# A change to a kernel

A Trainium2 kernel in raw Bass. Each change is traced through the code before it is run; then its result is given, and at the end why.

## The inputs

From the reference program:

~~~python
D_MODEL = 1024
BATCH = 1
SEQ = 512
DEPTH = 1
ATTN_HEADS = 8
ATTN_KV_HEADS = 2
HEAD_DIM = 64
ATTN_WIDTH = ATTN_HEADS * HEAD_DIM
WINDOW = 128
ATTN_BLOCK = 128
N_BUCKETS = 32
MAX_DISTANCE = 128
SSD_HEADS = 8
SSD_HEAD_DIM = 64
SSD_INNER = SSD_HEADS * SSD_HEAD_DIM
SSD_STATE = 128
SSD_GROUPS = 2
SSD_CONV = 4
SSD_CHUNK = 128
MIX_WIDTH = ATTN_WIDTH + SSD_INNER
PEER_HEADS = 8
N_KEYS = 128
N_EXPERTS = N_KEYS * N_KEYS
PEER_KEY_DIM = 256
PEER_HALF = PEER_KEY_DIM // 2
PEER_TOPK = 16
PEER_BLOCK = 128
EPS = 1e-6
KV_COLS = ATTN_KV_HEADS * HEAD_DIM
XBC_COLS = SSD_INNER + 2 * SSD_GROUPS * SSD_STATE
OFF_K = ATTN_WIDTH
OFF_V = OFF_K + KV_COLS
OFF_Z = OFF_V + KV_COLS
OFF_XBC = OFF_Z + SSD_INNER
OFF_DT = OFF_XBC + XBC_COLS
IN_COLS = OFF_DT + SSD_HEADS
kernel_name = 'hymba_swa_ssd_peer_block'
_drawn_inputs = setup_inputs
def setup_inputs(seed: int = 0) -> dict:
    key = jax.random.key(seed)
    ks = jax.random.split(key, 20)
    f32 = jnp.float32
    nrm = lambda k, shape, scale: (jax.random.normal(k, shape, f32) * scale)
    dt0 = jnp.exp(jax.random.uniform(ks[5], (DEPTH, SSD_HEADS), f32)
                  * (math.log(0.1) - math.log(0.001)) + math.log(0.001))
    return {
        'x': nrm(ks[0], (BATCH, SEQ, D_MODEL), 1.0),
        'norm_mix': 1.0 + nrm(ks[1], (DEPTH, D_MODEL), 0.05),
        'w_in': nrm(ks[2], (DEPTH, D_MODEL, IN_COLS), D_MODEL ** -0.5),
        'conv_w': nrm(ks[3], (DEPTH, SSD_CONV, XBC_COLS), SSD_CONV ** -0.5),
        'conv_b': nrm(ks[4], (DEPTH, XBC_COLS), 0.02),
        'dt_bias': dt0 + jnp.log(-jnp.expm1(-dt0)),
        'a_log': jnp.log(jax.random.uniform(ks[6], (DEPTH, SSD_HEADS), f32, 1.0, 16.0)),
        'd_skip': 1.0 + nrm(ks[7], (DEPTH, SSD_HEADS), 0.1),
        'ssd_norm_w': 1.0 + nrm(ks[8], (DEPTH, SSD_INNER), 0.05),
        'attn_sinks': nrm(ks[9], (DEPTH, ATTN_HEADS), 1.0),
        'w_out': nrm(ks[10], (DEPTH, MIX_WIDTH, D_MODEL), MIX_WIDTH ** -0.5),
        'rel_bias': nrm(ks[11], (N_BUCKETS, ATTN_HEADS), 0.5),
        'norm_ffn': 1.0 + nrm(ks[12], (DEPTH, D_MODEL), 0.05),
        'w_query': nrm(ks[13], (DEPTH, D_MODEL, PEER_HEADS * PEER_KEY_DIM), D_MODEL ** -0.5),
        'sub_keys1': nrm(ks[14], (DEPTH, N_KEYS, PEER_HALF), PEER_HALF ** -0.5),
        'sub_keys2': nrm(ks[15], (DEPTH, N_KEYS, PEER_HALF), PEER_HALF ** -0.5),
        'expert_down': nrm(ks[16], (DEPTH, N_EXPERTS, D_MODEL), D_MODEL ** -0.5),
        'expert_up': nrm(ks[17], (DEPTH, N_EXPERTS, D_MODEL), PEER_HEADS ** -0.5),
        'norm_final': 1.0 + nrm(ks[18], (D_MODEL,), 0.05),
    }
def setup_inputs(seed=0):
    import zlib
    import numpy as np
    out = dict(_drawn_inputs(seed))
    spreads = {}
    factors = {'attn_sinks': 3.907}
    for name, (base, spread) in spreads.items():
        noise = np.random.default_rng([zlib.crc32(name.encode()), seed]).standard_normal(out[name].shape)
        drawn = base * np.exp(spread * noise) if base else spread * noise
        out[name] = __import__('jax').numpy.asarray(drawn.astype(out[name].dtype))
    for name, factor in factors.items():
        out[name] = (out[name] * factor).astype(out[name].dtype)
    return out
~~~

## The kernel

This version passes the check below. Parts that the changes do not touch are left out, as marked.

~~~python
import itertools
import math
from contextlib import ExitStack
import numpy as np
import concourse.bass as bass
from concourse import mybir
ALU = mybir.AluOpType
ACT = mybir.ActivationFunctionType
AX = mybir.AxisListType
F32 = mybir.dt.float32
I32 = mybir.dt.int32
U32 = mybir.dt.uint32
P = 128
D = 1024
KT = D // P
SEQ = 512
NT = SEQ // P
HEADS, KV_HEADS, HD = 8, 2, 64
WINDOW = 128
N_BUCKETS, MAX_DISTANCE = 32, 128
SH, SP, SN, SG = 8, 64, 128, 2
SR = SH // SG
CONV = 4
XBC = SH * SP + 2 * SG * SN
NXB = XBC // P
PH, NK, TOPK = 8, 128, 16
SLOTS = PH * TOPK
NS = 4 * SLOTS
NQ = 4 * PH
EPS = 1e-6
NEG = -1e30
LOWEST = -3.0e38
LW = 3 * P
RING = 5
VW = P + SH
S_VD = NXB
S_K = NXB + 1
S_Q = NXB + 2
STEPS = NXB + 6
NBLK = NXB + 9
HEAD_ORDER = (0, 1, 4, 5, 2, 3, 6, 7)
RING_E = 10
OUT_HEADS = 3
SHARE = 4
def steps_through(n):
    return n + 1 if n < NXB else n + 2
def ring_slot(n):
    return n % RING if n <= NXB + 4 else (3, 0, 1, 2)[n - NXB - 5]
LAST_IN_RING = [max((i for i in range(n) if ring_slot(i) == ring_slot(n)), default=None) for n in range(NBLK)]
LOADS_IN_RING = [1 + sum(ring_slot(i) == ring_slot(n) for i in range(n)) for n in range(NBLK)]
def by_dve(s):
    return s < OUT_HEADS * TOPK and s % SHARE == SHARE - 1
DVE_DONE = list(itertools.accumulate(int(by_dve(s)) for s in range(NS)))
PE_DONE = [s + 1 - DVE_DONE[s] for s in range(NS)]
GROUPS = []
# ... lines 56 to 58 left out
N_BEFORE = {s0: i for i, (s0, _) in enumerate(itertools.chain(*GROUPS))}
GROUP_OF = [i for i, (_, _n) in enumerate(itertools.chain(*GROUPS)) for _ in range(_n)]
def layer(nc, x, x_t, w_in_blocks, w_vd, norm_mix, conv_w, conv_b, dt_bias, a_log, d_skip, ssd_norm_w, sinks, w_out,
          rel_bias, bucket_line, norm_ffn, w_query, keys1_t, keys2_t, experts_du, norm_final, out):
    line_dram = nc.dram_tensor("line_scratch", (P, HEADS * LW), F32, kind="Internal").ap()
    with ExitStack() as ctx:
        def sb(name, shape, dt=F32):
            return ctx.enter_context(nc.sbuf_tensor(name, shape, dt))
        SEMS = {}
        def sem(name):
            if name not in SEMS:
                SEMS[name] = ctx.enter_context(nc.semaphore(name))
            return SEMS[name]
# ... lines 72 to 75 left out
        def slot(i, n=1, of=arena):
            return of[:, i * D:(i + n) * D]
        xnT = slot(0, 4).rearrange("p (t k c) -> p t k c", t=NT, k=KT)
        ring = slot(4, RING).rearrange("p (s k c) -> p s k c", s=RING, k=KT)
        PAD = CONV - 1
# ... lines 81 to 119 left out
        def diag(s):
            return diags[:, s % 8, :]
# ... lines 122 to 130 left out
        part = one[:, 448:480].rearrange("p (s k) -> p s k", s=2)
# ... lines 132 to 146 left out
        wn = sb("wn", [P, 512])
        wmix = sb("wmix", [P, KT])
        rb = sb("rb", [N_BUCKETS + 1, HEADS])
        hrow = sb("hrow", [P, 4, SH])
# ... lines 151 to 156 left out
        ps = [ctx.enter_context(nc.psum_tensor(f"ps{i}", [P, 512], F32)) for i in range(8)]
        B_XS, B_BC, B_SEG, B_OFF, B_ACUM, B_ATT, B_SUM = 2, 3, (4, 5), 4, 5, (6, 7), 6
        MIX_BANKS = [(0, 1), (6, 0), (6, 3), (3, 3)]
        XT_BANKS = [(1, 1), (0, 2), (0, 2), (0, 2)]
        def step_bank(n):
            return n % 4 if n < NXB else (n - S_K) % 2
        def z_bank(t):
            return 0 if t else 1
        def out_bank(c, b):
            return b if c == 0 else 2 * b
        def query_bank(q):
            return 1 if q < 2 or q % 2 == 0 else 3
        def acc(t, b):
            return ps[6 - 2 * (t % 2) + b]
        def heads(z):
            return z.rearrange("p (h c) -> p h c", h=SH)
        def per_head(z):
            return z.unsqueeze(2).to_broadcast([P, SH, SP])
        block = ctx.enter_context(nc.Block())
        def link(eng, ins, name, count):
            count[name] = count.get(name, 0) + 1
            ins.then_inc(sem(name), 1)
            eng.wait_ge(sem(name), count[name])
        LOADS = {}
        @block.sync
        def _(sp):
            def block_in(n):
                sp.dma_start(ring[:, ring_slot(n)], w_in_blocks[n].rearrange("p (k c) -> p k c", k=KT)
                             ).then_inc(sem(f"ring{ring_slot(n)}"), 16)
            for t in range(NT):
                sp.dma_start(xnT[:, t], x_t[t].rearrange("p (k c) -> p k c", k=KT)).then_inc(sem(f"xt_in{t}"), 16)
                if t == 0:
                    sp.dma_start(wmix[:], norm_mix).then_inc(sem("wmix_in"), 16)
                    block_in(0)
            block_in(1)
            for t in range(NT):
                sp.dma_start(h[:, t, :], x[0, t * P:(t + 1) * P, :]).then_inc(sem(f"x_in{t}"), 16)
            sp.dma_start(buckets, bucket_line).then_inc(sem("line_in"), 16)
            sp.dma_start(rb[0:N_BUCKETS, :], rel_bias).then_inc(sem("line_in"), 16)
            for n in range(2, NBLK):
                if n >= RING:
                    sp.wait_ge(sem("step_ps"), steps_through(LAST_IN_RING[n]))
                block_in(n)
                if n == 2:
                    sp.dma_start(cw, conv_w).then_inc(sem("conv_in"), 16)
                    sp.dma_start(cb, conv_b).then_inc(sem("conv_in"), 16)
                if n == 4:
                    sp.dma_start(w_vd_sb, w_vd.rearrange("p (k c) -> p k c", k=KT)).then_inc(sem("wvd_in"), 16)
                    for i, row in enumerate((dt_bias, a_log, d_skip, sinks)):
                        sp.dma_start(hrow[:, i, :], row.to_broadcast([P, SH])).then_inc(sem("rows_in"), 16)
                    sp.dma_start(wn[:], ssd_norm_w.to_broadcast([P, 512])).then_inc(sem("rows_in"), 16)
                    sp.dma_start(keysT[:, 0, :], keys1_t).then_inc(sem("keys_in"), 16)
                    sp.dma_start(keysT[:, 1, :], keys2_t).then_inc(sem("keys_in"), 16)
                if n == 6:
                    sp.wait_ge(sem("line_done"), 1)
                    spread = bass.AP(line_dram.tensor, 0, [[LW, HEADS], [HEADS * LW, P], [1, LW]])
                    sp.dma_start(spread, line.unsqueeze(1).to_broadcast([HEADS, P, LW])).then_inc(sem("line_out"), 16)
                if n == 9:
                    sp.wait_ge(sem("line_out"), 16)
                    skew = bass.AP(line_dram.tensor, P - 1, [[HEADS * LW - 1, P], [LW, HEADS], [1, 2 * P]])
                    sp.dma_start(bias, skew).then_inc(sem("bias_in"), 16)
                if n == 11:
                    sp.dma_start(wo, w_out.rearrange("(k p) c -> p k c", p=P)).then_inc(sem("wo_in"), 16)
                if n == 12:
                    sp.dma_start(early_w, norm_ffn.to_broadcast([P, D])).then_inc(sem("early_w_in"), 16)
                if n == 14:
                    for q in range(2):
                        sp.dma_start(w_head[q], w_query[q].rearrange("p (k j c) -> p k j c", k=KT, j=2)
                                     ).then_inc(sem(f"wq_in{q}"), 16)
            sp.wait_ge(sem("z_ps"), NT)
            for q in (2, 3):
                if q == 3:
                    sp.wait_ge(sem("gated"), NT)
                sp.dma_start(w_head[q], w_query[q].rearrange("p (k j c) -> p k j c", k=KT, j=2)).then_inc(sem(f"wq_in{q}"), 16)
            sp.wait_ge(sem("wo_half"), 4)
            sp.wait_ge(sem("off_ps"), NT - 1)
            for j in range(2):
                sp.dma_start(w_head[4][:, :, j, :], w_query[4].rearrange("p (k j c) -> p k j c", k=KT, j=2)[:, :, j, :]
                             ).then_inc(sem("wq_in4"), 16)
            sp.wait_ge(sem("wo_half"), 2 * NT)
            for q in range(5, PH):
                sp.dma_start(w_head[q], w_query[q].rearrange("p (k j c) -> p k j c", k=KT, j=2)
                             ).then_inc(sem(f"wq_in{q}"), 16)
            sp.dma_start(w_ffn, norm_ffn.to_broadcast([P, D])).then_inc(sem("wffn_in"), 16)
            sp.dma_start(w_fin, norm_final.rearrange("o (k c) -> o k c", k=KT).to_broadcast([P, KT, P])
                         ).then_inc(sem("wffn_in"), 16)
            for t in range(NT):
                for b in range(2):
                    sp.wait_ge(sem("final_ready"), 2 * t + b + 1)
                    half = slice(512 * b, 512 * b + 512)
                    sp.dma_start(out[0, t * P:(t + 1) * P, half], xn2[t % 2][:, half]).then_inc(sem(f"stored{t}"), 16)
            for t in range(NT):
                sp.wait_ge(sem(f"stored{t}"), 32)
        @block.gpsimd
        def _(gp):
# ... lines 252 to 262 left out
            def skip(c):
                gp.wait_ge(sem("nat_sb"), 2 * c + 1)
                if c == 0:
                    gp.wait_ge(sem("rows_in"), 80)
                link(gp, g.tensor_tensor(heads(yb[:, c, :]), heads(xs), per_head(hrow[:, 2, :]), ALU.mult), "y_skip", n)
            def state_decay(c):
                gp.wait_ge(sem("off_ps"), c)
                gp.wait_ge(sem("decays"), 3 * c + 2)
                gp.wait_ge(sem("state_ready"), c)
                link(gp, g.tensor_tensor(heads(state[:]), heads(state[:]), per_head(sm[:, 2, :]), ALU.mult),
                     "state_dec", n)
            def add_off(c):
                gp.wait_ge(sem("off_read"), c)
                link(gp, g.tensor_tensor(yb[:, c, :], yb[:, c, :], y2, ALU.add), "y_off", n)
            def gate(c):
                gp.wait_ge(sem("diag_read"), c + 1)
                gp.wait_ge(sem("z_taken"), c + 1)
                link(gp, g.tensor_tensor(yb[:, c, :], yb[:, c, :], zs[c], ALU.mult), "gated", n)
            def gather(s):
# ... lines 282 to 301 left out
                if s >= RING_E:
                    user = s - RING_E
                    if by_dve(user):
                        gp.wait_ge(sem("row_added"), DVE_DONE[user])
                    else:
                        gp.wait_ge(sem("row_free"), PE_DONE[user])
                gp.indirect_dma_start(rows[b], None, experts_du, bass.IndirectOffsetOnAxis(
# ... lines 309 to 338 left out
            gather(15)
            gather(16)
            gather(17)
            gather(18)
            gather(19)
            for s in range(20, NS):
                gather(s)
        @block.scalar
        def _(act):
            n = {}
            def copy(o, i, name, func=ACT.Copy, **kw):
                link(act, nc.scalar.activation(o, i, func, **kw), name, n)
            for t in range(NT):
                act.wait_ge(sem(f"x_in{t}"), 16)
                copy(slot(19), h[:, t, :], "sq_x", ACT.Square, accum_out=ss[:, t:t + 1])
            act.wait_ge(sem("x_rms"), 1)
            act.wait_ge(sem("const"), LOADS["const"])
            for t in range(NT):
                copy(r_diag[:, t, :], ident[:], "r_diag", scale=ss[:, 8 + t:9 + t])
            act.wait_ge(sem("r_ps"), 1)
            copy(r_all, ps[5][:], "r_all")
            act.wait_ge(sem("line_ps"), 1)
            copy(line, ps[4][0:HEADS, 0:LW], "line_done")
            act.wait_ge(sem("conv_in"), 32)
            for j in range(NXB):
                act.wait_ge(sem("conv_done"), j + 1)
                copy(xconv[:, j, :], xconv[:, j, :], "conv_act", ACT.Silu, bias=cb[:, j:j + 1])
            def values():
                act.wait_ge(sem("dt_taken"), 2)
                for t in range(NT):
                    copy(v_sb[:, t, :], ps[6 + t // 2][:, t % 2 * VW:t % 2 * VW + P], "v_out", scale=ss[:, 8 + t:9 + t])
            def dt_exps():
                act.wait_ge(sem("dt_abs"), 1)
                copy(dtv[:, 2, :], dtv[:, 1, :], "dt_exp", ACT.Exp, scale=-1.0)
                copy(hrow[:, 1, :], hrow[:, 1, :], "dt_exp", ACT.Exp)
            def gates_z(t):
                act.wait_ge(sem("z_ps"), t + 1)
                act.wait_ge(sem("rz_ready"), 1)
                copy(zs[t], ps[z_bank(t)][:], "z_tanh", ACT.Tanh, scale=rz[:, 0, t:t + 1])
# ... lines 378 to 401 left out
            def ssd_decay(c):
                for g in range(SG):
                    act.wait_ge(sem("seg_sb"), SH * c + SR * (g + 1))
                    copy(decay[:, g], decay[:, g], "seg_exp", ACT.Exp)
            def softmax(c, part):
                if part == 0:
                    act.wait_ge(sem("neg_max"), c + 1)
                k0 = 0 if c else P
                for hh in range(4 * part, 4 * part + 4):
                    copy(prob[:, hh, k0:], prob[:, hh, k0:], "prob_exp", ACT.Exp, bias=sm[:, 6, hh:hh + 1],
                         accum_out=sm[:, 8, hh:hh + 1])
                if part:
                    copy(sm[:, 9, :], sm[:, 7, :], "prob_exp", ACT.Exp)
            def turned(c, b):
                act.wait_ge(sem("pt_ps"), 4 * c + b + 1)
                if c:
                    copy(probT[:, b, :], ps[B_ATT[b % 2]][:], "pt_sb")
                else:
                    late = ps[B_ATT[b % 2]][:].rearrange("p (i q) -> p i q", i=4)[:, 1::2, :]
                    copy(probT[:, b, :].rearrange("p (i q) -> p i q", i=4)[:, 1::2, :], late, "pt_sb")
            def mixed(c, part):
                act.wait_ge(sem(("mixA_ps", "mixS_ps")[part]), c + 1)
                if part == 0 and c > 1:
                    act.wait_ge(sem("off_ps"), c - 1)
                copy(mixT[c][:, 4 * part:4 * part + 4, :], ps[MIX_BANKS[c][part]][:].rearrange("p (k t) -> p k t", k=4),
                     ("mixA_sb", "mixS_sb")[part])
            def squared_half(b):
                act.wait_ge(sem("h_mixed"), b + 1)
                copy(one[:, 512 * b:512 * b + 512], h[:, 0, 512 * b:512 * b + 512], "sq_h", ACT.Square,
                     accum_out=ss[:, 4 * b:4 * b + 1] if b else ss[:, 0:1])
            def squared(t):
                if t == 1:
                    act.wait_ge(sem("wo_half"), 2 * NT)
                else:
                    act.wait_ge(sem(f"stored{t - 2}"), 32)
                act.wait_ge(sem("h_mixed"), 2 * t + 2)
                copy(xn2[t % 2], h[:, t, :], "sq_h", ACT.Square, accum_out=ss[:, 4 + t:5 + t])
            def transposed(t, b):
                act.wait_ge(sem("xn2T_ps"), 2 * t + b + 1)
                copy(xn2T[:, 4 * b:4 * b + 4, :], ps[XT_BANKS[t][b]][:].rearrange("p (k t) -> p k t", k=4), "xn2T_sb")
            def query(q):
                act.wait_ge(sem("q_ps"), q + 1)
                copy(qT[:, q % 2], ps[query_bank(q)][:, 0:256].rearrange("p (j t) -> p j t", j=2), "q_sb")
            def keyed(q):
                act.wait_ge(sem("s_ps"), q + 1)
                if q >= 3:
                    act.wait_ge(sem("found"), q - 2)
                copy(score[:, q % 3], ps[query_bank(q)][:, 256:512].rearrange("p (h n) -> p h n", h=2), "s_sb")
            def exp_gates(q):
                act.wait_ge(sem("found"), q + 1)
                nc.scalar.activation(eg[:, q % 2], tdiff[:, q % 2], ACT.Exp, accum_out=gsum[:, q % 2, 0:1]
                                     ).then_inc(sem("gate_exp"), 1)
            def group(s0, n_slots):
                part = slice(s0 % 16, s0 % 16 + n_slots)
                act.wait_ge(sem("dots"), s0 + n_slots)
                nc.scalar.activation(gel[:, part], pre[:, part], ACT.Gelu).then_inc(sem("gelu"), 1)
                act.wait_ge(sem("act_ready"), N_BEFORE[s0] + 1)
                if s0 == 0:
                    act.wait_ge(sem("gated"), 2)
                for s in range(s0, s0 + n_slots):
                    if by_dve(s):
                        continue
                    if s >= 8:
                        act.wait_ge(sem("row_free"), PE_DONE[s - 8])
                    nc.scalar.activation(diag(s), ident[:], ACT.Copy, scale=actv[:, s % 16:s % 16 + 1]
                                         ).then_inc(sem("diag"), 1)
            def final_squares(t):
                act.wait_ge(sem("acc_half"), t + 1)
                copy(xn2[t % 2][:, 0:512], acc(t, 0)[:], "fin_sq", ACT.Square, accum_out=ss[:, 12:13])
                act.wait_ge(sem("row_free"), PE_DONE[SLOTS * (t + 1) - 1])
                copy(xn2[t % 2][:, 512:], acc(t, 1)[:], "fin_sq", ACT.Square, accum_out=ss[:, 13:14])
# ... lines 473 to 502 left out
            softmax(2, 1)
            query(0)
            turned(2, 0)
            keyed(0)
            turned(2, 1)
            gates_z(2)
# ... lines 509 to 521 left out
            turned(3, 3)
            query(1)
            group(0, 1)
            group(1, 1)
            mixed(3, 0)
            keyed(1)
            mixed(2, 1)
            group(2, 2)
            mixed(3, 1)
            query(2)
            group(4, 4)
            group(8, 4)
            query(3)
            keyed(2)
            exp_gates(1)
            group(12, 4)
            group(16, 4)
            group(20, 4)
            query(4)
            keyed(3)
            group(24, 4)
            exp_gates(2)
            group(28, 4)
            group(32, 4)
            exp_gates(3)
            group(36, 4)
            keyed(4)
            group(40, 4)
            group(44, 4)
            for q in range(OUT_HEADS, NQ):
                t, r = divmod(q, PH)
                for s0, n_slots in GROUPS[q]:
                    group(s0, n_slots)
                    done = s0 + n_slots - q * TOPK
                    if done == 8 and t and r == 0:
                        final_squares(t - 1)
                    if done == 8 and t + 1 < NT and r == 4:
                        squared(t + 1)
                    if done == 12:
                        if q + 2 < NQ:
                            query(q + 2)
                        if q + 1 < NQ:
                            exp_gates(q + 1)
                    if done == 16:
                        if q + 2 < NQ:
                            keyed(q + 2)
                        if t + 1 < NT and r == 5:
                            transposed(t + 1, 0)
                            transposed(t + 1, 1)
            final_squares(NT - 1)
        @block.vector
        def _(dve):
            n = {}
            v = nc.vector
            def go(ins, name="dve_step"):
                link(dve, ins, name, n)
            def rms(o, i, over, name):
# ... lines 579 to 585 left out
                for step in range(3):
                    last = name if step == 2 else "dve_step"
                    if cols == 1:
                        go(v.scalar_tensor_tensor(t, o, m, o, ALU.mult, ALU.mult))
                        go(v.scalar_tensor_tensor(o, t, 1.5, o, ALU.add, ALU.mult), last)
                    else:
                        go(v.tensor_tensor(t, o, m, ALU.mult))
                        go(v.tensor_tensor(t, t, o, ALU.mult))
                        go(v.tensor_scalar(t, t, -0.5, 1.5, ALU.mult, ALU.add))
                        go(v.tensor_tensor(o, o, t, ALU.mult), last)
            go(v.memset(rb[N_BUCKETS:N_BUCKETS + 1, :], 1.0), "rb_ones")
            dve.wait_ge(sem("wmix_in"), 16)
            for t in range(NT):
                dve.wait_ge(sem(f"xt_in{t}"), 16)
                for b in range(2):
                    four = xnT[:, t, 4 * b:4 * b + 4, :]
                    go(v.tensor_tensor(four, four, wmix[:, 4 * b:4 * b + 4].unsqueeze(2).to_broadcast([P, 4, P]),
                                       ALU.mult), "xT_sb")
            dve.wait_ge(sem("sq_x"), NT)
            rms(ss[:, 8:12], ss[:, 0:4], 1.0 / D, "x_rms")
            dve.wait_ge(sem("r_all"), 1)
            go(v.tensor_scalar(rz[:, 0, :], ss[:, 8:12], 0.5, None, ALU.mult), "rz_ready")
            go(v.scalar_tensor_tensor(rz[:, 1, :], rz[:, 0, :], 1.0 / 512, rz[:, 0, :], ALU.mult, ALU.mult))
            def z_product(t):
                dve.wait_ge(sem("z_tanh"), t + 1)
                go(v.scalar_tensor_tensor(zs[t], zs[t], 1.0, ps[z_bank(t)][:], ALU.add, ALU.mult), "z_taken")
            def projected(n_step, o):
                dve.wait_ge(sem("step_ps"), n_step + 1)
                go(v.tensor_tensor(o, ps[step_bank(n_step)][:], r_all, ALU.mult), "proj_out")
            for j in range(NXB):
# ... lines 616 to 620 left out
                for k in range(1, CONV):
                    go(v.scalar_tensor_tensor(xconv[:, j, :], xraw[:, j, k:k + SEQ], cw[:, k, j:j + 1], xconv[:, j, :],
                                              ALU.mult, ALU.add), "conv_done" if k == CONV - 1 else "dve_step")
            u, ab, ex, s, s2, accum, dt, a = (dtv[:, i, :] for i in range(8))
            as4 = lambda z: z.rearrange("p (t h) -> p t h", t=NT)
            def time_steps():
# ... lines 627 to 642 left out
                TERMS = 9
# ... lines 644 to 668 left out
            def ssd_segments(c):
                for g in range(SG):
                    dve.wait_ge(sem("seg_ps"), SG * c + g + 1)
                    for r in range(SR):
                        v.tensor_scalar(decay[:, g, r * P:(r + 1) * P], ps[B_SEG[g]][:, r * P:(r + 1) * P],
                                        sm[:, 0, SR * g + r:SR * g + r + 1], 0.0, ALU.subtract, ALU.min
                                        ).then_inc(sem("seg_sb"), 1)
            def ssd_masks(c):
                for g in range(SG):
                    dve.wait_ge(sem("seg_exp"), SG * c + g + 1)
                    dg = decay[:, g].rearrange("p (r l) -> p r l", r=SR)
                    go(v.tensor_tensor(dg, dg, cbT[:, g * P:(g + 1) * P].unsqueeze(1).to_broadcast([P, SR, P]),
                                       ALU.mult), "lm_ready")
# ... lines 682 to 694 left out
            def ssd_diagonal(c):
                dve.wait_ge(sem("y_ps"), c + 1)
                dve.wait_ge(sem("y_skip"), c + 1)
                if c:
                    dve.wait_ge(sem("y_off"), c)
                go(v.tensor_tensor(yb[:, c, :], yb[:, c, :], ps[B_XS][:], ALU.add), "diag_read")
            def ssd_norm(c):
                dve.wait_ge(sem("gated"), c + 1)
                if c:
                    dve.wait_ge(sem("mixS_ps"), c)
                go(v.tensor_tensor_reduce(mix_s, yb[:, c, :], yb[:, c, :], 1.0, 0.0, ALU.mult, ALU.add, sm[:, 5, 0:1]))
                rms(sm[:, 5, 1:2], sm[:, 5, 0:1], rz[:, 1, c:c + 1], "dve_step")
                go(v.tensor_tensor(sm[:, 5, 1:2], sm[:, 5, 1:2], rz[:, 0, c:c + 1], ALU.mult))
                go(v.scalar_tensor_tensor(mix_s, yb[:, c, :], sm[:, 5, 1:2], wn[:], ALU.mult, ALU.mult), "mixS_ready")
            def scores(c, part):
                k0 = 0 if c else P
                if c and part == 0:
                    dve.wait_ge(sem("pv_ps"), c)
                if c == 0 and part == 0:
                    dve.wait_ge(sem("bias_in"), 16)
                dve.wait_ge(sem("score_ps"), 2 * c + part + 1)
                for i in range(2):
                    b = 2 * part + i
                    src = ps[B_ATT[i]][:].rearrange("p (h k) -> p h k", h=2)
                    go(v.scalar_tensor_tensor(prob[:, 2 * b:2 * b + 2, k0:], src[:, :, k0:], float(HD) ** -0.5,
                                              bias[:, 2 * b:2 * b + 2, k0:], ALU.mult, ALU.add), "score_sb")
            def maxima(c):
                k0 = 0 if c else P
                go(v.tensor_reduce(sm[:, 10, :], prob[:, :, k0:], AX.X, ALU.max))
                go(v.tensor_tensor(sm[:, 10, :], sm[:, 10, :], hrow[:, 3, :], ALU.max))
                go(v.tensor_tensor(sm[:, 7, :], hrow[:, 3, :], sm[:, 10, :], ALU.subtract))
                go(v.tensor_scalar(sm[:, 6, :], sm[:, 10, :], -1.0, None, ALU.mult), "neg_max")
            def attended(c):
                dve.wait_ge(sem("prob_exp"), 9 * c + 9)
                go(v.tensor_tensor(sm[:, 11, :], sm[:, 8, :], sm[:, 9, :], ALU.add))
                go(v.reciprocal(sm[:, 11, :], sm[:, 11, :]))
                dve.wait_ge(sem("pv_ps"), c + 1)
                if c:
                    dve.wait_ge(sem("mixA_ps"), c)
                go(v.tensor_tensor(heads(mix_a), heads(ps[B_SUM][:]), per_head(sm[:, 11, :]), ALU.mult), "mixA_ready")
            def add_projection(c, b):
                dve.wait_ge(sem("wo_half"), 2 * c + b + 1)
                half = slice(512 * b, 512 * b + 512)
                go(v.tensor_tensor(h[:, c, half], h[:, c, half], ps[out_bank(c, b)][:], ALU.add), "h_mixed")
# ... lines 739 to 751 left out
            def half_step(s_, ins):
                n[f"half{s_}"] = n.get(f"half{s_}", 0) + 1
                ins.then_inc(sem(f"half{s_}"), 1)
            def half_wait(s_):
                dve.wait_ge(sem(f"half{s_}"), n[f"half{s_}"])
# ... lines 757 to 776 left out
            def search_sums(q):
                go(v.tensor_tensor(sums.rearrange("p (a b) -> p a b", a=TOPK),
                                   pval[:, 0, :].unsqueeze(2).to_broadcast([P, TOPK, TOPK]),
                                   pval[:, 1, :].unsqueeze(1).to_broadcast([P, TOPK, TOPK]), ALU.add))
                go(v.max(tval[:, 0:8], sums))
                go(v.max_index(tpos[:, 0:8], tval[:, 0:8], sums))
                go(v.match_replace(sums, tval[:, 0:8], sums, LOWEST))
                go(v.max(tval[:, 8:16], sums))
                go(v.max_index(tpos[:, 8:16], tval[:, 8:16], sums))
                v.tensor_scalar(tdiff[:, q % 2], tval, tval[:, 0:1], None, ALU.subtract).then_inc(sem("found"), 1)
            def search_indices(q):
                v.tensor_scalar(digit[:, 0, :], tpos, 4, None, ALU.logical_shift_right).then_inc(sem("digit"), 1)
                v.tensor_scalar(digit[:, 1, :], tpos, 15, None, ALU.bitwise_and).then_inc(sem("digit"), 1)
                dve.wait_ge(sem("digit"), 2 * q + 2)
                go(v.tensor_copy(digf, digit))
                go(v.tensor_tensor(hit, digf.unsqueeze(3).to_broadcast([P, 2, TOPK, TOPK]),
                                   iota16.unsqueeze(1).unsqueeze(1).to_broadcast([P, 2, TOPK, TOPK]), ALU.is_equal))
                go(v.tensor_tensor(hit, hit, pidf.unsqueeze(2).to_broadcast([P, 2, TOPK, TOPK]), ALU.mult))
                go(v.tensor_reduce(part, hit, AX.X, ALU.add))
                go(v.scalar_tensor_tensor(idx[:, q // PH % 2, q % PH * TOPK:(q % PH + 1) * TOPK], part[:, 0, :],
                                          float(NK), part[:, 1, :], ALU.mult, ALU.add), "routed")
            def add_row(s):
                t = s // SLOTS
                if DVE_DONE[s] > 1:
                    dve.wait_ge(sem("row_added"), DVE_DONE[s] - 1)
                dve.wait_ge(sem("act_ready"), GROUP_OF[s] + 1)
                v.scalar_tensor_tensor(h[:, t, :], rows[s % RING_E][:, D:2 * D], actv[:, s % 16:s % 16 + 1], h[:, t, :],
                                       ALU.mult, ALU.add).then_inc(sem("row_added"), 1)
            def dots(s0, n_slots):
                for s in range(s0, s0 + n_slots):
                    dve.wait_ge(sem(f"row{s % RING_E}"), 16 * (s // RING_E + 1))
                    down = rows[s % RING_E][:, 0:D]
                    v.tensor_tensor_reduce(down, down, xn2[s // SLOTS % 2], 1.0, 0.0, ALU.mult, ALU.add,
                                           pre[:, s % 16:s % 16 + 1]).then_inc(sem("dots"), 1)
                    if s == s0 and s and by_dve(s - 1):
                        add_row(s - 1)
            def gates(s0, n_slots):
                q = s0 // TOPK
                part = slice(s0 % 16, s0 % 16 + n_slots)
                if s0 % TOPK == 0:
                    dve.wait_ge(sem("gate_exp"), q + 1)
                    go(v.reciprocal(gsum[:, q % 2, 1:2], gsum[:, q % 2, 0:1]))
                dve.wait_ge(sem("gelu"), N_BEFORE[s0] + 1)
                v.scalar_tensor_tensor(actv[:, part], gel[:, part], gsum[:, q % 2, 1:2], eg[:, q % 2, part],
                                       ALU.mult, ALU.mult).then_inc(sem("act_ready"), 1)
            def finish(t):
                final = xn2[t % 2]
                dve.wait_ge(sem("fin_sq"), 2 * t + 2)
                go(v.tensor_tensor(ss[:, 14:15], ss[:, 12:13], ss[:, 13:14], ALU.add))
                rms(ss[:, 15:16], ss[:, 14:15], 1.0 / D, "dve_step")
                for b in range(2):
                    half = slice(512 * b, 512 * b + 512)
                    quarter = lambda z: z.rearrange("p (k c) -> p k c", k=4)
                    go(v.scalar_tensor_tensor(quarter(final[:, half]), quarter(acc(t, b)[:]), ss[:, 15:16],
                                              w_fin[:, 4 * b:4 * b + 4, :], ALU.mult, ALU.mult), "final_ready")
# ... lines 832 to 930 left out
            for q in range(OUT_HEADS, NQ):
                t, r = divmod(q, PH)
                for s0, n_slots in GROUPS[q]:
                    dots(s0, n_slots)
                    gates(s0, n_slots)
                    done = s0 + n_slots - q * TOPK
                    if q == OUT_HEADS and done == 4:
                        add_projection(NT - 1, 1)
                    if done == 4 and q + 1 < NQ:
                        search_sums(q + 1)
                    if done == 8 and q + 1 < NQ:
                        search_indices(q + 1)
                    if done == 12 and r == 0 and t:
                        finish(t - 1)
                    if done == 16 and q + 2 < NQ:
                        search_halves(q + 2)
                    if done == 12:
                        if r == 4 and t + 1 < NT:
                            if t == 0:
                                dve.wait_ge(sem("wffn_in"), 32)
                            norm_ffn_tile(t + 1, w_ffn)
            finish(NT - 1)
        @block.tensor
        def _(pe):
            mm = nc.tensor.matmul
            pe.wait_ge(sem("const"), LOADS["const"])
            def project_tile(t):
                for k in range(KT):
                    if k % 4 == 0:
                        pe.wait_ge(sem("xT_sb"), 2 * t + k // 4 + 1)
                    last = mm(ps[0][:, t * P:(t + 1) * P], ring[:, 0, k, :], xnT[:, t, k, :],
                              start=(k == 0), stop=(k == KT - 1))
                return last
            def project(n_step):
                bank = ps[step_bank(n_step)]
                b = n_step if n_step < S_VD else n_step - 1
                pe.wait_ge(sem(f"ring{ring_slot(b)}"), 16 * LOADS_IN_RING[b])
                if n_step >= S_K:
                    pe.wait_ge(sem("proj_out"), n_step - S_K + (5 if n_step < S_K + 2 else 7))
                elif n_step >= 4:
                    pe.wait_ge(sem("proj_out"), n_step - 3)
                for k in range(KT):
                    last = mm(bank[:].rearrange("p (t c) -> p t c", t=NT), ring[:, ring_slot(b), k, :], xnT[:, :, k, :], start=(k == 0), stop=(k == KT - 1))
                last.then_inc(sem("step_ps"), 1)
            def project_z(t):
                if t == 0:
                    for i in range(4):
                        pe.wait_ge(sem(f"ring{ring_slot(NXB + 5 + i)}"), 16 * LOADS_IN_RING[NXB + 5 + i])
                    pe.wait_ge(sem("proj_out"), NXB + 4)
                elif t == 1:
                    pe.wait_ge(sem("h_mixed"), 1)
                else:
                    pe.wait_ge(sem("z_taken"), t)
                for i in range(4):
                    for k in range(KT):
                        last = mm(ps[z_bank(t)][:, i * P:(i + 1) * P], xnT[:, t, k, :],
                                  ring[:, ring_slot(NXB + 5 + i), k, :], start=(k == 0), stop=(k == KT - 1))
                last.then_inc(sem("z_ps"), 1)
            def project_values():
                pe.wait_ge(sem("wvd_in"), 16)
                for t in range(NT):
                    for k in range(KT):
                        last = mm(ps[6 + t // 2][:, t % 2 * VW:(t % 2 + 1) * VW], xnT[:, t, k, :],
                                  w_vd_sb[:, k, :], start=(k == 0), stop=(k == KT - 1))
                last.then_inc(sem("step_ps"), 1)
            a = dtv[:, 7, :]
            def ssd_start(c):
                tc = slice(c * P, (c + 1) * P)
                ac = a[:, c * SH:(c + 1) * SH]
                if c == 0:
                    pe.wait_ge(sem("conv_act"), NXB)
                    pe.wait_ge(sem("a_ready"), 1)
                else:
                    pe.wait_ge(sem("seg_sb"), SH * c)
                    pe.wait_ge(sem("diag_read"), c)
# ... lines 1006 to 1008 left out
                for j in range(4):
                    nc.tensor.transpose(ps[B_XS][:, j * P:(j + 1) * P], xconv[:, j, tc], ident[:])
                for g in range(SG if c < NT - 1 else 0):
                    nc.tensor.transpose(ps[B_BC][:, g * P:(g + 1) * P], xconv[:, 4 + g, tc], ident[:])
                for g in range(SG):
# ... lines 1014 to 1030 left out
            def ssd_off(c):
                tc = slice(c * P, (c + 1) * P)
                pe.wait_ge(sem("seg_sb"), SH * c + SR)
                pe.wait_ge(sem("state_ready"), c)
                for g in range(SG):
                    last = mm(ps[B_OFF][:, g * 256:(g + 1) * 256], xconv[:, 6 + g, tc], state[:, g * 256:(g + 1) * 256],
                              start=True, stop=True)
                last.then_inc(sem("off_ps"), 1)
            def ssd_state(c):
                pe.wait_ge(sem("nat_sb"), 2 * c + 2)
                pe.wait_ge(sem("xend"), c + 1)
                for g in range(SG):
                    last = mm(ps[B_BC][:, g * 256:(g + 1) * 256], bnat[:, g * P:(g + 1) * P],
                              xend[:, g * 256:(g + 1) * 256], start=True, stop=True)
                last.then_inc(sem("state_ps"), 1)
            def ssd_diagonal(c):
                pe.wait_ge(sem("lm_ready"), SG * (c + 1))
                for hh in range(SH):
                    last = mm(ps[B_XS][:, hh * SP:(hh + 1) * SP], decay[:, hh // SR, (hh % SR) * P:(hh % SR + 1) * P],
                              xdt[:, hh * SP:(hh + 1) * SP], start=True, stop=True)
                last.then_inc(sem("y_ps"), 1)
# ... lines 1052 to 1070 left out
            def turn_probs(c, b):
                pe.wait_ge(sem("prob_exp"), 9 * c + 2 * b + 2)
                if b >= 2:
                    pe.wait_ge(sem("pt_sb"), 4 * c + b - 1)
                for hh in (2 * b, 2 * b + 1):
                    for kb in range(0 if c else 1, 2):
                        i = (hh % 2) * 2 + kb
                        last = nc.tensor.transpose(ps[B_ATT[b % 2]][:, i * P:(i + 1) * P],
                                                   prob[:, hh, kb * P:(kb + 1) * P], ident[:])
                last.then_inc(sem("pt_ps"), 1)
            def attend(c):
                pe.wait_ge(sem("pt_sb"), 4 * c + 3)
                for hh in range(HEADS):
                    kv = hh // 2 % 2
                    if hh == 6:
                        pe.wait_ge(sem("pt_sb"), 4 * c + 4)
                    for kb in range(0 if c else 1, 2):
                        i = (hh % 2) * 2 + kb
                        last = mm(ps[B_SUM][:, hh * HD:(hh + 1) * HD], probT[:, hh // 2, i * P:(i + 1) * P],
                                  v_sb[:, c - 1 + kb, kv * HD:(kv + 1) * HD], start=(kb == 0 or c == 0),
                                  stop=(kb == 1))
                last.then_inc(sem("pv_ps"), 1)
# ... lines 1093 to 1110 left out
            def out_piece(c, b, k):
# ... lines 1112 to 1122 left out
                if k == KT - 1:
                    ins.then_inc(sem("wo_half"), 1)
            def out_half(c, b):
                for k in range(KT):
                    out_piece(c, b, k)
            def transpose_normed(t, part):
                if part == 0:
                    pe.wait_ge(sem("xn2_ready"), t + 1)
                    if t == 1:
                        pe.wait_ge(sem("h_mixed"), 2 * NT)
                elif t == 0:
                    pe.wait_ge(sem("xn2T_sb"), 1)
                for k in range(4 * part, 4 * part + 4):
                    last = nc.tensor.transpose(ps[XT_BANKS[t][part]][:, k % 4 * P:(k % 4 + 1) * P],
                                               xn2[t % 2][:, k * P:(k + 1) * P], ident[:])
                last.then_inc(sem("xn2T_ps"), 1)
            def query(q):
                if q < PH:
                    pe.wait_ge(sem(f"wq_in{q}"), 32 if q == 4 else 16)
                if q % PH == 0:
                    pe.wait_ge(sem("xn2T_sb"), 2 * (q // PH) + 2)
                if q in (1, 2):
                    pe.wait_ge(sem("s_sb"), q)
                elif q == 3:
                    pe.wait_ge(sem("mixS_sb"), NT)
                elif q > 3:
                    pe.wait_ge(sem("s_sb"), q - 1)
                w = w_head[q % PH]
                for j in range(2):
                    for k in range(KT):
                        last = mm(ps[query_bank(q)][:, j * P:(j + 1) * P], w[:, k, j, :], xn2T[:, k, :],
                                  start=(k == 0), stop=(k == KT - 1))
                last.then_inc(sem("q_ps"), 1)
            def keyed(q):
                pe.wait_ge(sem("q_sb"), q + 1)
                if q == 0:
                    pe.wait_ge(sem("keys_in"), 32)
                for j in range(2):
                    last = mm(ps[query_bank(q)][:, 256 + j * P:256 + (j + 1) * P], qT[:, q % 2, j, :], keysT[:, j, :],
                              start=True, stop=True)
                last.then_inc(sem("s_ps"), 1)
            def expert(s):
                t = s // SLOTS
                pe.wait_ge(sem("diag"), PE_DONE[s])
                if s % SLOTS == 0:
                    if t == 0:
                        pe.wait_ge(sem("mixA_ready"), NT)
                    elif t == 1:
                        pe.wait_ge(sem("off_read"), NT - 1)
                        pe.wait_ge(sem("seg_sb"), SH * NT)
                    else:
                        pe.wait_ge(sem("final_ready"), 2 * (t - 1))
                up = rows[s % RING_E][:, D:2 * D]
                for b in range(2):
                    last = mm(acc(t, b)[:], diag(s), up[:, b * 512:(b + 1) * 512],
                              start=(s % SLOTS == 0), stop=False, skip_group_check=True)
                    if b == 0 and s % SLOTS == SLOTS - 1:
                        last.then_inc(sem("acc_half"), 1)
                last.then_inc(sem("row_free"), 1)
            def experts(s0, n_slots):
                for s in range(s0, s0 + n_slots):
                    if not by_dve(s):
                        expert(s)
            def pieces(first, end):
                for i in range(first, end):
                    out_piece(1 + i // TOPK, i % TOPK // KT, i % KT)
            def add_residual(t):
                pe.wait_ge(sem("h_mixed"), 2 * t + 2)
                if t == 0:
                    pe.wait_ge(sem("row_added"), DVE_DONE[-1])
                for b in range(2):
                    mm(acc(t, b)[:], ident[:], h[:, t, b * 512:(b + 1) * 512], start=False, stop=False,
                       skip_group_check=True)
            pe.wait_ge(sem("ring0"), 16)
            project_tile(0)
            project_tile(1)
            project_tile(2)
            project_tile(3).then_inc(sem("step_ps"), 1)
            project(1)
            project(2)
            pe.wait_ge(sem("r_diag"), NT)
            mm(ps[5][:], ones[:], r_diag.rearrange("p t c -> p (t c)"), start=True, stop=True).then_inc(sem("r_ps"), 1)
            pe.wait_ge(sem("line_in"), 32)
            pe.wait_ge(sem("rb_ones"), 1)
            mm(ps[4][0:HEADS, 0:LW], rb[:], buckets, start=True, stop=True).then_inc(sem("line_ps"), 1)
            for n_step in range(3, NXB):
# ... lines 1209 to 1250 left out
            scores(2, 1)
            query(0)
            ssd_off(2)
            project_z(2)
            turn_probs(2, 0)
            keyed(0)
            turn_probs(2, 1)
            ssd_state(2)
# ... lines 1259 to 1269 left out
            turn_probs(3, 0)
            query(1)
            turn_probs(3, 1)
            turn_mix(1, 1)
# ... lines 1274 to 1277 left out
            turn_mix(3, 0)
            keyed(1)
            turn_mix(2, 1)
            pieces(0, 4)
            experts(0, 1)
            query(2)
            turn_mix(3, 1)
            pieces(4, 8)
            experts(1, 1)
            keyed(2)
            experts(2, 2)
            experts(4, 4)
            pieces(8, 12)
            query(3)
            experts(8, 4)
            pieces(12, 16)
            pieces(16, 20)
            experts(12, 4)
            keyed(3)
            pieces(20, 24)
            experts(16, 4)
            experts(20, 4)
            query(4)
            pieces(24, 28)
            experts(24, 4)
            pieces(28, 32)
            experts(28, 4)
            pieces(32, 36)
            experts(32, 4)
            pieces(36, 40)
            keyed(4)
            pieces(40, 44)
            experts(36, 4)
            experts(40, 4)
            experts(44, 4)
            pieces(44, 48)
            for q in range(OUT_HEADS, NQ):
                t, r = divmod(q, PH)
                for s0, n_slots in GROUPS[q]:
                    experts(s0, n_slots)
                    done = s0 + n_slots - q * TOPK
                    if done == 8 and r == PH - 1:
                        add_residual(t)
                    if done == 8 and q + 2 < NQ:
                        query(q + 2)
                    if done == 12 and q + 2 < NQ:
                        keyed(q + 2)
                    if done == 12 and r == 5 and t + 1 < NT:
                        transpose_normed(t + 1, 0)
                        transpose_normed(t + 1, 1)
# ... lines 1328 to 1335 left out
    which = np.where(n < exact, n, large)
# ... lines 1337 to 1341 left out
def kernel(**inputs):
# ... lines 1343 to 1358 left out
    def by_rows(m):
        return _np.ascontiguousarray(m.reshape(KT, P, m.shape[1]).transpose(1, 0, 2).reshape(P, -1))
    host = {
        "x": g["x"], "x_t": g["x"][0].reshape(NT, P, KT, P).transpose(0, 3, 2, 1).reshape(NT, P, KT * P), "w_in_blocks": _np.stack([by_rows(w[:, c]) for c in cols]), "w_vd": by_rows(w[:, v_dt]),
        "norm_mix": g["norm_mix"][0].reshape(KT, P).T,
        "conv_w": g["conv_w"][0].reshape(CONV, NXB, P).transpose(2, 0, 1), "conv_b": g["conv_b"][0].reshape(NXB, P).T,
        "dt_bias": g["dt_bias"],
# ... lines 1366 to 1374 left out
    for name, a in host.items():
        a = _np.ascontiguousarray(a)
        arrays[f"in_{name}_dram"] = a
        args.append(nc.dram_tensor(f"in_{name}_dram", a.shape, _mybir.dt.from_np(a.dtype), kind="ExternalInput").ap())
    out = nc.dram_tensor("out_0_dram", (1, SEQ, D), F32, kind="ExternalOutput").ap()
# ... lines 1380 to 1383 left out
~~~

## The check

Each version is built for the chip and then run in the instruction-level simulator with its race detector on. The run must end, and the outputs must be finite and agree with the reference within bounds. A version can fail by a data race, a semaphore race, a deadlock, NaN or inf, wrong values, a read of memory that it has not written, or a refusal by the build. The simulator fills memory that was never written with NaN and refuses most reads of bytes that still belong to an earlier tile.

## Change 1, to the kernel above

~~~diff
--- before.py
+++ after.py
@@ -183,11 +183,16 @@
             def block_in(n):
                 sp.dma_start(ring[:, ring_slot(n)], w_in_blocks[n].rearrange("p (k c) -> p k c", k=KT)
                              ).then_inc(sem(f"ring{ring_slot(n)}"), 16)
-            for t in range(NT):
+            for b in range(2):
+                part = slice(4 * b, 4 * b + 4)
+                sp.dma_start(xnT[:, 0, part], x_t[0].rearrange("p (k c) -> p k c", k=KT)[:, part]
+                             ).then_inc(sem(("first_x", "xt_in0")[b]), 16)
+                if b == 0:
+                    sp.dma_start(wmix[:], norm_mix).then_inc(sem("wmix_in"), 16)
+                sp.dma_start(ring[:, 0, part], w_in_blocks[0].rearrange("p (k c) -> p k c", k=KT)[:, part]
+                             ).then_inc(sem(("first_in", "ring0")[b]), 16)
+            for t in range(1, NT):
                 sp.dma_start(xnT[:, t], x_t[t].rearrange("p (k c) -> p k c", k=KT)).then_inc(sem(f"xt_in{t}"), 16)
-                if t == 0:
-                    sp.dma_start(wmix[:], norm_mix).then_inc(sem("wmix_in"), 16)
-                    block_in(0)
             block_in(1)
             for t in range(NT):
                 sp.dma_start(h[:, t, :], x[0, t * P:(t + 1) * P, :]).then_inc(sem(f"x_in{t}"), 16)
@@ -207,15 +212,14 @@
                     sp.dma_start(wn[:], ssd_norm_w.to_broadcast([P, 512])).then_inc(sem("rows_in"), 16)
                     sp.dma_start(keysT[:, 0, :], keys1_t).then_inc(sem("keys_in"), 16)
                     sp.dma_start(keysT[:, 1, :], keys2_t).then_inc(sem("keys_in"), 16)
-                if n == 6:
+                if n == 7:
                     sp.wait_ge(sem("line_done"), 1)
                     spread = bass.AP(line_dram.tensor, 0, [[LW, HEADS], [HEADS * LW, P], [1, LW]])
                     sp.dma_start(spread, line.unsqueeze(1).to_broadcast([HEADS, P, LW])).then_inc(sem("line_out"), 16)
-                if n == 9:
+                if n == 11:
                     sp.wait_ge(sem("line_out"), 16)
                     skew = bass.AP(line_dram.tensor, P - 1, [[HEADS * LW - 1, P], [LW, HEADS], [1, 2 * P]])
                     sp.dma_start(bias, skew).then_inc(sem("bias_in"), 16)
-                if n == 11:
                     sp.dma_start(wo, w_out.rearrange("(k p) c -> p k c", p=P)).then_inc(sem("wo_in"), 16)
                 if n == 12:
                     sp.dma_start(early_w, norm_ffn.to_broadcast([P, D])).then_inc(sem("early_w_in"), 16)
@@ -228,9 +232,10 @@
                 if q == 3:
                     sp.wait_ge(sem("gated"), NT)
                 sp.dma_start(w_head[q], w_query[q].rearrange("p (k j c) -> p k j c", k=KT, j=2)).then_inc(sem(f"wq_in{q}"), 16)
-            sp.wait_ge(sem("wo_half"), 4)
             sp.wait_ge(sem("off_ps"), NT - 1)
-            for j in range(2):
+            for j in (1, 0):
+                if j == 0:
+                    sp.wait_ge(sem("wo_half"), 4)
                 sp.dma_start(w_head[4][:, :, j, :], w_query[4].rearrange("p (k j c) -> p k j c", k=KT, j=2)[:, :, j, :]
                              ).then_inc(sem("wq_in4"), 16)
             sp.wait_ge(sem("wo_half"), 2 * NT)
@@ -537,7 +542,6 @@
             group(12, 4)
             group(16, 4)
             group(20, 4)
-            query(4)
             keyed(3)
             group(24, 4)
             exp_gates(2)
@@ -545,9 +549,10 @@
             group(32, 4)
             exp_gates(3)
             group(36, 4)
-            keyed(4)
+            query(4)
             group(40, 4)
             group(44, 4)
+            keyed(4)
             for q in range(OUT_HEADS, NQ):
                 t, r = divmod(q, PH)
                 for s0, n_slots in GROUPS[q]:
@@ -596,8 +601,8 @@
             go(v.memset(rb[N_BUCKETS:N_BUCKETS + 1, :], 1.0), "rb_ones")
             dve.wait_ge(sem("wmix_in"), 16)
             for t in range(NT):
-                dve.wait_ge(sem(f"xt_in{t}"), 16)
                 for b in range(2):
+                    dve.wait_ge(sem("first_x" if t + b == 0 else f"xt_in{t}"), 16)
                     four = xnT[:, t, 4 * b:4 * b + 4, :]
                     go(v.tensor_tensor(four, four, wmix[:, 4 * b:4 * b + 4].unsqueeze(2).to_broadcast([P, 4, P]),
                                        ALU.mult), "xT_sb")
@@ -958,6 +963,8 @@
                 for k in range(KT):
                     if k % 4 == 0:
                         pe.wait_ge(sem("xT_sb"), 2 * t + k // 4 + 1)
+                        if t == 0 and k:
+                            pe.wait_ge(sem("ring0"), 16)
                     last = mm(ps[0][:, t * P:(t + 1) * P], ring[:, 0, k, :], xnT[:, t, k, :],
                               start=(k == 0), stop=(k == KT - 1))
                 return last
@@ -1193,7 +1200,7 @@
                 for b in range(2):
                     mm(acc(t, b)[:], ident[:], h[:, t, b * 512:(b + 1) * 512], start=False, stop=False,
                        skip_group_check=True)
-            pe.wait_ge(sem("ring0"), 16)
+            pe.wait_ge(sem("first_in"), 16)
             project_tile(0)
             project_tile(1)
             project_tile(2)
@@ -1297,7 +1304,6 @@
             pieces(20, 24)
             experts(16, 4)
             experts(20, 4)
-            query(4)
             pieces(24, 28)
             experts(24, 4)
             pieces(28, 32)
@@ -1305,11 +1311,12 @@
             pieces(32, 36)
             experts(32, 4)
             pieces(36, 40)
-            keyed(4)
+            query(4)
             pieces(40, 44)
             experts(36, 4)
             experts(40, 4)
             experts(44, 4)
+            keyed(4)
             pieces(44, 48)
             for q in range(OUT_HEADS, NQ):
                 t, r = divmod(q, PH)
~~~

### Trace

1. The diff, in order.
- SP start: `xnT[:, 0]` and `ring[:, 0]` are each loaded in two halves of four k-blocks. New semaphores are `first_x` and `first_in`; the second halves use `xt_in0` and `ring0`.
- SP loop: the line spread moves from n == 6 to n == 7, and the skewed read into `bias` from 9 to 11, beside the `wo` load.
- SP tail: `w_head[4]` loads j = 1 after `off_ps` only, and j = 0 after `wo_half` 4.
- ACT: `query(4)` moves behind `group(36, 4)`, `keyed(4)` behind `group(44, 4)`.
- DVE: the wait becomes `first_x` for t = b = 0.
- PE: `first_in` at the start, `ring0` at k = 4 of tile 0; `query(4)` and `keyed(4)` move later.

2. Does each half of `xnT[:, 0]` arrive before DVE scales it? For t=0, b=0, `t + b == 0` picks `first_x` ≥ 16, whose only DMA writes blocks 0..3, exactly the operand. For t=0, b=1 it picks `xt_in0` ≥ 16, raised by the load of 4..7. For t=1, b=0 the sum is 1, so `xt_in1`; t=3 takes `xt_in3`. The load of 4..7 may be in flight while DVE writes 0..3, but the bytes are disjoint. Each semaphore has one increment of 16, so the Trainium skill's warning about two DMAs sharing a count does not apply. `wmix_in` keeps its own wait, and DVE can reach it because SP issues that load without waiting.

3. Are the ring halves guarded on PE? `pe.wait_ge(sem("first_in"), 16)` precedes `project_tile(0)`; k = 0..3 read `ring[:, 0, 0..3]` after that and after `xT_sb` ≥ 1. At k = 4, `xT_sb` ≥ 2 and then `if t == 0 and k:` waits `ring0` ≥ 16. Tiles 1 to 3 follow in PE order.
The later count: slot 0 is reused by n=5, then 10, then 14. `LOADS_IN_RING[5]` is 2, so PE waits 32. Block 0 still contributes just 16 to `ring0`, from its second half, so the totals hold. Block 5 waits `steps_through(0)` = 1 of `step_ps`, raised after `project_tile(3)`, which follows both load waits. No old load can overlap the new one.

4. New operands: `ring[:, 0, part]` is [128, 4, 128], matching the source slice, fp32 on both sides and on the SP queue. `part` is assigned inside SP's own function, which uses no outer `part`. `block_in(0)` is gone, but `block_in(1)` and `range(2, NBLK)` remain, so every block is loaded.

5. Can the moved line spread stall SP? NXB = 8 and NBLK = 17. At n=7 slot 2's last block is 2, so SP first needs `step_ps` 3, then `line_done`. PE raises step 3 in `project(2)`, then runs the r and line matmuls. These need `r_diag`, `line_in` and `rb_ones`; the line loads were issued before n=2. ACT's `r_all` and `line_done` copies need no later ring block. The wait is met.

6. Does bias at n=11 close a cycle? Slots for 8, 9, 10, 11 are 3, 4, 0, 1, with previous blocks 3, 4, 5, 6, so the waits are 4, 5, 6 and 7. These are convolution projections; none of the printed ones waits on `bias_in`. The only printed reader, DVE's `scores`, waits `bias_in` ≥ 16 at c = 0, part 0 before `prob` is written from `bias`. The skewed read still waits `line_out` ≥ 16, so its DRAM source is complete. That wait now stands after blocks 10 and 11 rather than before them, so `line` may be read for longer. Its address lies in left-out lines; the printed `wo`, `early_w` and later loads still follow the `line_out` wait. No printed overwriter precedes it.

7. `w_head[4]`: is j = 1 free at `off_ps` 3? That count is raised by `ssd_off`, called for chunks 1 to 3 by the increments waited for, whose reads are `xconv[:, 6 + g, tc]` and `state`. The former condition also had `wo_half` 4, which j = 0 retains. Which bytes each half shares is in the left-out definitions, so the printed lines neither show nor exclude a conflict on j = 1. The consumer side closes: PE waits `wq_in4` ≥ 32, and both DMAs add 16, so only the full sum passes. The intermediate value is not used.

8. Is there a cycle from the moved `query(4)`? PE order is now experts(32, 4), pieces(36, 40), query(4), pieces(40, 44), experts(36), (40), (44), keyed(4), pieces(44, 48). ACT order is group(36), query(4), group(40), group(44), keyed(4).
- ACT group(36): largest PE slot 38 waits `row_free` for slot 30; experts(28, 4) is ahead of PE's query(4).
- PE query(4) needs `s_sb` ≥ 3, from ACT `keyed(2)` far earlier, and `wq_in4`, whose last gate `wo_half` 4 is met by piece 15 (two halves of chunk 0 plus two of chunk 1).
- ACT query(4) waits `q_ps` 5, not dependent on experts(36).
- ACT group(40): slot 42 waits for slot 34, in experts(32, 4). group(44): slot 46 waits for slot 38, in experts(36, 4), after query(4) and needing only group(36)'s diagonals.
- PE keyed(4) waits `q_sb` 5, and ACT does that copy before group(40). ACT keyed(4) then waits `s_ps` 5. No loop among these.

9. Could DVE wait for `s_sb` 5 before it serves group(44)? ACT now delivers `keyed(4)` only after `act_ready` for group 44. If DVE's `search_halves(4)` stood before `gates(44, 4)`, the three would lock. That DVE sequence is left out. The printed loop places `search_halves(q + 2)` at `done == 16`, and its first call there is head 5, so head 4's call belongs to the left-out part; a place at the end of head 2 would agree with the new ACT order. This remains undetermined, not a finding.

10. Banks and buffers for the late head 4. `query_bank(4)` is 1; pieces of chunks 1 to 3 use `out_bank` = 0 or 2, the accumulators for t=0 are 6 and 7, and head 3 uses bank 3. Head 2's ACT read of bank 1 ended by `s_sb` 3. `keyed(4)` starts bank 1 columns 256..511 after `q_sb` 5, so ACT has left the query half; the Trainium skill's rule that a first matmul clears bits over the whole bank harms no open group, as the query groups are finished. `qT[:, 0]` was last read by PE `keyed(2)`, before `query(4)`'s increment. `score[:, 1]` is protected by `found` ≥ 2. `xn2T` is replaced only in the later loop at r == 5, after PE's earlier queries.

11. Link counts: `q_sb`, `s_sb`, `q_ps` and `s_ps` are still raised in head order, 3 then 4 then 5 in the loop, so no count names a different head. `query(5)` in the loop waits `s_sb` ≥ 4 and `wq_in5`, whose SP gate `wo_half` 8 comes from pieces(44, 48), before that loop.

12. Forecast: every printed ordering holds. The riskiest new access visible is PE's read of the second half of ring slot 0, closed by `pe.wait_ge(sem("ring0"), 16)` at k = 4. What remains are the unseen aliasing of `w_head[4]`'s j = 1 half and DVE's place for `search_halves(4)`. A pass is expected.

Verdict before the run: it passes the check (chance of passing: 77 in 100).

### Result

The version passed the check. It also gave the right result on a Trainium2 chip.

## Why change 1 passed

A near version failed with a semaphore race:

~~~text
SemaphoreRace: DVE (I-4387) waits for semaphore $100 xt_in0 >= 16, which can be met by SP (I-52) (incremented it to 16) and also by SP (I-53) (incremented it to 32): on hardware the wait may pass after either.
~~~

From that version to this one:

~~~diff
--- before.py
+++ after.py
@@ -187,5 +187,9 @@
                 part = slice(4 * b, 4 * b + 4)
                 sp.dma_start(xnT[:, 0, part], x_t[0].rearrange("p (k c) -> p k c", k=KT)[:, part]
-                             ).then_inc(sem("xt_in0"), 16)
+                             ).then_inc(sem(("first_x", "xt_in0")[b]), 16)
+                if b == 0:
+                    sp.dma_start(wmix[:], norm_mix).then_inc(sem("wmix_in"), 16)
+                sp.dma_start(ring[:, 0, part], w_in_blocks[0].rearrange("p (k c) -> p k c", k=KT)[:, part]
+                             ).then_inc(sem(("first_in", "ring0")[b]), 16)
             for t in range(1, NT):
                 sp.dma_start(xnT[:, t], x_t[t].rearrange("p (k c) -> p k c", k=KT)).then_inc(sem(f"xt_in{t}"), 16)
@@ -350,8 +354,4 @@
             def copy(o, i, name, func=ACT.Copy, **kw):
                 link(act, nc.scalar.activation(o, i, func, **kw), name, n)
-            first = w_in_blocks[0].rearrange("p (k c) -> p k c", k=KT)
-            act.dma_start(ring[:, 0, 0:4], first[:, 0:4]).then_inc(sem("first_in"), 16)
-            act.dma_start(wmix[:], norm_mix).then_inc(sem("wmix_in"), 16)
-            act.dma_start(ring[:, 0, 4:], first[:, 4:]).then_inc(sem("ring0"), 16)
             for t in range(NT):
                 act.wait_ge(sem(f"x_in{t}"), 16)
@@ -543,5 +543,4 @@
             group(16, 4)
             group(20, 4)
-            query(4)
             keyed(3)
             group(24, 4)
@@ -551,7 +550,8 @@
             exp_gates(3)
             group(36, 4)
-            keyed(4)
+            query(4)
             group(40, 4)
             group(44, 4)
+            keyed(4)
             for q in range(OUT_HEADS, NQ):
                 t, r = divmod(q, PH)
@@ -603,5 +603,5 @@
             for t in range(NT):
                 for b in range(2):
-                    dve.wait_ge(sem(f"xt_in{t}"), 16 * b + 16 if t == 0 else 16)
+                    dve.wait_ge(sem("first_x" if t + b == 0 else f"xt_in{t}"), 16)
                     four = xnT[:, t, 4 * b:4 * b + 4, :]
                     go(v.tensor_tensor(four, four, wmix[:, 4 * b:4 * b + 4].unsqueeze(2).to_broadcast([P, 4, P]),
@@ -1305,5 +1305,4 @@
             experts(16, 4)
             experts(20, 4)
-            query(4)
             pieces(24, 28)
             experts(24, 4)
@@ -1313,9 +1312,10 @@
             experts(32, 4)
             pieces(36, 40)
-            keyed(4)
+            query(4)
             pieces(40, 44)
             experts(36, 4)
             experts(40, 4)
             experts(44, 4)
+            keyed(4)
             pieces(44, 48)
             for q in range(OUT_HEADS, NQ):
~~~

The easiest place to break is the split load of `xnT[:, 0]`. Both halves are issued on SP with no wait between them, and DVE scales the first half on its own.

This version gives each half its own semaphore. `(("first_x", "xt_in0")[b])` raises `first_x` for k-blocks 0 to 3 and `xt_in0` for 4 to 7, and DVE waits with `dve.wait_ge(sem("first_x" if t + b == 0 else f"xt_in{t}"), 16)`. Each is raised once, by 16, so each wait has one producer.

The near version raised `xt_in0` for both halves, and DVE waited `16 * b + 16 if t == 0 else 16`. The message names that wait, `xt_in0 >= 16`, met by I-52 or by I-53, which bring the count to 16 and 32. The Trainium skill's DMA page gives the deciding rule: with two DMAs in flight on one semaphore, the later DMA's early engine completions can fill the count before the earlier one has fully landed. The checker's message enforces it here.

`wq_in4` also takes two DMAs, but PE waits for 32, which only both together reach. The `ring[:, 0]` halves are separated alike, by `first_in` and by `ring0` at k = 4. The kernel before the change loaded `xnT[:, 0]` in one DMA, so `xt_in0 >= 16` had one producer.

The trace in hindsight. The forecast was right. Step 2 decided it: it followed `first_x` and `xt_in0` to one DMA each and named the shared-count hazard that the near version hit. Step 3 did the same for `ring0`, and step 7 for the full count of 32 on `wq_in4`.

Three places rested on left-out lines: the address of `line` in step 6, the bytes of the j = 1 half of `w_head[4]` in step 7, and DVE's place for `search_halves(4)` in step 9, which the step left undetermined. The simulator pass settles that step 9's deadlock does not occur there, and that the checker found no conflict in the other two.

To carry over. When one load is split into two DMAs so that a consumer can start on the first part, check that the early wait has a semaphore raised by that part alone, or that the other part's increment is ordered after that wait or after the first part's increment. With neither order, a shared semaphore serves only a wait for the full sum.
